# A change to a kernel

A Trainium2 kernel in Tile for eight cores. Each change is traced through the code before it is run; then its result is given, and at the end why.

## The inputs

From the reference program:

~~~python
D_MODEL = 2048
BATCH = 1
SEQ = 512
DEPTH = 2
CHUNK = 64
N_MEM = 256
N_EVEN = (DEPTH + 1) // 2
N_ODD = DEPTH // 2
EPS = 1e-6
A_HEADS = 8
A_HEAD_DIM = 128
A_WIDTH = A_HEADS * A_HEAD_DIM
A_CONV = 4
B_HEADS = 8
B_QK_DIM = 64
B_QK_WIDTH = B_HEADS * 2 * B_QK_DIM
B_V_DIM = 2 * B_QK_DIM
B_WIDTH = B_HEADS * B_V_DIM
Q_BLOCK = 128
ROPE_THETA = 10000.0
C_WIDTH = D_MODEL
C_CONV = 3
M_HEADS = 4
M_HEAD_DIM = 128
M_WIDTH = M_HEADS * M_HEAD_DIM
AB_SIZES = (3 * A_WIDTH, A_WIDTH, A_HEADS, A_HEADS, B_QK_WIDTH, B_QK_WIDTH, B_WIDTH, B_WIDTH)
AB_IN = 4 * A_WIDTH + 2 * A_HEADS + 2 * B_QK_WIDTH + 2 * B_WIDTH
AB_OUT = A_WIDTH + B_WIDTH
kernel_name = 'hybrid_gdn_diffattn_shortconv_trunk'
_drawn_inputs = setup_float32
def setup_float32(seed: int = 0) -> dict:
    key = jax.random.key(0)
    ks = jax.random.split(key, 22)
    f32 = jnp.float32
    def normal(k, shape, scale):
        return jax.random.normal(k, shape, f32) * scale
    def gain(k, shape):
        return 1.0 + normal(k, shape, 0.05)
    dt = jnp.exp(jax.random.uniform(ks[10], (N_EVEN, A_HEADS), f32, math.log(1e-3), math.log(1e-1)))
    return {
        'x': normal(ks[0], (BATCH, SEQ, D_MODEL), 1.0),
        'mem': normal(ks[1], (BATCH, N_MEM, D_MODEL), 1.0),
        'norm_pre': gain(ks[2], (DEPTH, D_MODEL)),
        'norm_post': gain(ks[3], (DEPTH, D_MODEL)),
        'xattn_norm_pre': gain(ks[4], (DEPTH, D_MODEL)),
        'xattn_norm_post': gain(ks[5], (DEPTH, D_MODEL)),
        'mem_norm': gain(ks[6], (DEPTH, D_MODEL)),
        'ab_w_in': normal(ks[7], (N_EVEN, D_MODEL, AB_IN), D_MODEL ** -0.5),
        'a_conv': normal(ks[8], (N_EVEN, A_CONV, 3 * A_WIDTH), A_CONV ** -0.5),
        'a_A_log': jnp.log(jax.random.uniform(ks[9], (N_EVEN, A_HEADS), f32, 1.0, 16.0)),
        'a_dt_bias': jnp.log(jnp.expm1(dt)),
        'a_out_norm': gain(ks[11], (N_EVEN, A_HEAD_DIM)),
        'b_lambda': normal(ks[12], (N_EVEN, 4, B_QK_DIM), 0.1),
        'b_out_norm': gain(ks[13], (N_EVEN, B_V_DIM)),
        'ab_w_out': normal(ks[14], (N_EVEN, AB_OUT, D_MODEL), AB_OUT ** -0.5),
        'c_w_in': normal(ks[15], (N_ODD, D_MODEL, 4 * C_WIDTH), D_MODEL ** -0.5),
        'c_conv': normal(ks[16], (N_ODD, C_CONV, C_WIDTH), C_CONV ** -0.5),
        'c_w_out': normal(ks[17], (N_ODD, C_WIDTH, D_MODEL), C_WIDTH ** -0.5),
        'm_w_q': normal(ks[18], (DEPTH, D_MODEL, 2 * M_WIDTH), D_MODEL ** -0.5),
        'm_w_kv': normal(ks[19], (DEPTH, D_MODEL, 2 * M_WIDTH), D_MODEL ** -0.5),
        'm_w_o': normal(ks[20], (DEPTH, M_WIDTH, D_MODEL), M_WIDTH ** -0.5),
    }
def setup_float32(seed=0):
    import zlib
    import numpy as np
    out = dict(_drawn_inputs(seed))
    spreads = {}
    factors = {}
    for name, (base, spread) in spreads.items():
        noise = np.random.default_rng([zlib.crc32(name.encode()), seed]).standard_normal(out[name].shape)
        drawn = base * np.exp(spread * noise) if base else spread * noise
        out[name] = jnp.asarray(drawn.astype(out[name].dtype))
    for name, factor in factors.items():
        out[name] = (out[name] * factor).astype(out[name].dtype)
    return out
def setup_inputs():
    return {k: jnp.asarray(v).astype(jnp.bfloat16) for k, v in setup_float32(0).items()}
~~~

## The kernel

This version passes the check below. Parts that the changes do not touch are left out, as marked.

~~~python
import math
import ml_dtypes
import numpy as np
import concourse.bass as bass
from concourse import mybir
BF = mybir.dt.bfloat16
F32 = mybir.dt.float32
ALU = mybir.AluOpType
ACT = mybir.ActivationFunctionType
AX = mybir.AxisListType
P = 128
T = 512
D = 2048
NM = 256
# ... lines 15 to 17 left out
GROUPS = [list(range(8))]
# ... lines 19 to 53 left out
    for lv in range(7):
        s = 1 << lv
        same = (i[:, None] // (2 * s)) == (i[None, :] // (2 * s))
# ... lines 57 to 72 left out
def kernel(tc, ins, outs):
    nc = tc.nc
    V, S, G, PE, SP = nc.vector, nc.scalar, nc.gpsimd, nc.tensor, nc.sync
# ... lines 76 to 82 left out
    def dram(nm):
        t = ins[nm]
        return t.tensor if hasattr(t, "tensor") else t
    with (
        tc.sbuf_pool(name="wp", bufs=1) as wp,
        tc.sbuf_pool(name="ap", bufs=1) as ap,
        tc.sbuf_pool(name="sp", bufs=2) as sp,
# ... lines 90 to 92 left out
    ):
        def gd(shape=None, dt=F32, name="gd"):
            return gdp.tile(shape or [P, T], dt, tag="gd", name=name)
        def pj(shape=None, dt=F32, name="pj"):
            return pjp.tile(shape or [P, T], dt, tag="pj", name=name)
        def st(shape=None, dt=F32, name="st"):
            return stp.tile(shape or [P, T], dt, tag="st", name=name)
        ipc = tc.sbuf_pool(name="ip", bufs=1)
        ip = ipc.__enter__()
        S.preload_act_table_set("natural_log_exp_and_others")
        h0g = ap.tile([P, 16, T], BF, tag="gat", bufs=2, name="h0g")
        xv = ins["x"][0].rearrange("(t p) f -> t p f", p=P)
        xt = [ip.tile([P, D], BF, name="xt%d" % t) for t in range(4)]
        idt = ap.tile([P, P], BF, name="idt")
        gx = ap.tile([P, 16], BF, name="gx")
        gm = ap.tile([P, 2, 16], BF, name="gm")
        gr = ip.tile([P, P], BF, name="gr")
        gr2 = ap.tile([P, P], BF, name="gr2")
        V.memset(gr[:], 0.0)
        V.memset(gr2[:], 0.0)
# ... lines 113 to 118 stand in the diff
                out=gr[4 * s : 4 * s + 4, :],
                in_=ins["a_conv"][0, :, bass.ds(pid * 128 + s * 1024, 128)],
            )
        SP.dma_start(out=xt[2][:], in_=xv[2])
        SP.dma_start(out=xt[3][:], in_=xv[3])
        ident = idt[:]
# ... lines 125 to 128 left out
        i2048 = ap.tile([P, P], BF, name="i2048")
# ... lines 130 to 139 left out
        segoff = dict(ka=1024, qa=0, va=2048, qb=4112, kb=4112 + 1024, vb=4112 + 2048, za=3072, zb=4112 + 3072)
        wseg = {}
        wbg = wp.tile([P, 16, 16], BF, name="wbg")
        def load_seg(t, a, s):
            SP.dma_start(out=t[:, :, a, :], in_=wv[:, :, bass.ds(pid * 128 + segoff[s], 128)])
            wseg[s] = t[:, :, a, :]
# ... lines 146 to 154 stand in the diff
        cb = ap.tile([P, cb_np.shape[1]], BF, name="cb")
        SP.dma_start(out=cb[:], in_=cb_dram[:, :])
        load_seg(wbig[1], 1, "qb")
        for nm, base in (("norm_post", 0), ("xattn_norm_pre", 4), ("xattn_norm_post", 8)):
            SP.dma_start(out=gr2[base : base + 4, :], in_=ins[nm].rearrange("l (a f) -> (l a) f", f=P))
        SP.dma_start(out=gr2[14:16, :], in_=ins["norm_pre"][1:2, bass.ds(pid * 256, 256)].rearrange("l (a f) -> (l a) f", f=P))
        SP.dma_start(out=gr2[20:21, :], in_=ins["a_out_norm"][:, :])
        SP.dma_start(out=gr2[21:22, :], in_=ins["b_out_norm"][:, :])
        SP.dma_start(out=gr2[64:70, :], in_=ins["c_conv"][0].rearrange("j (a f) -> (j a) f", f=P))
        load_seg(wbig[2], 0, "kb")
        xin = ap.tile([P, 4, 256], BF, name="xin")
        SP.dma_start(out=xin[:], in_=ins["x"][0].rearrange("(t p) f -> p t f", p=P)[:, :, bass.ds(pid * 256, 256)])
        load_seg(wbig[2], 1, "vb")
        lpb = ap.tile([P, 256], BF, name="lpb")
        SP.dma_start(out=lpb[:], in_=bass.AP(tensor=dram("b_lambda"), offset=0, ap=[[0, P], [1, 256]]))
        load_seg(wbig[3], 0, "za")
        load_seg(wbig[3], 1, "zb")
        SP.dma_start(out=gm[:], in_=ins["mem_norm"].rearrange("l (p k) -> p l k", k=16))
        mt = ap.tile([P, 2, 16 * NM], BF, tag="gat", bufs=2, name="mt")
        memT = mt[:, 0].rearrange("p (k t) -> p k t", k=16)
        xm = mt[:, 1].rearrange("p (t d) -> p t d", t=2)
        SP.dma_start(out=xm, in_=ins["mem"][0].rearrange("(t p) f -> p t f", p=P))
        wkv, wq, wo, wout = {}, {}, {}, {}
# ... lines 178 to 180 left out
        wout["ab"] = wp.tile([P, 16, 256], BF, name="wo_ab")
        SP.dma_start(out=wout["ab"][:], in_=ins["ab_w_out"][0].rearrange("(k p) c -> p k c", p=P))
        def load_q(l, pool):
            wq[l] = pool.tile([P, 16, 2, P], BF, name="wq%d" % l)
            wo[l] = pool.tile([P, 4, 256], BF, name="wo%d" % l)
            res = []
            for a in range(2):
                res.append(SP.dma_start(
                    out=wq[l][:, :, a, :],
                    in_=ins["m_w_q"][l].rearrange("(k p) c -> p k c", p=P)[:, :, bass.ds((pid // 2) * 128 + a * 512, 128)],
                ))
            res.append(SP.dma_start(out=wo[l][:], in_=ins["m_w_o"][l].rearrange("(k p) c -> p k c", p=P)))
            return res
# ... lines 194 to 199 left out
        def after(dma, other, why):
            tc.add_manual_dep(
                dma.ins, other.ins.name,
                mybir.DependencyInfo(mybir.DependencyClass.Sync, mybir.DependencyReason.DATA), reason=why,
            )
        def gather(dst, src, pat="R p f -> S p R f", stream=None):
            with tc.collective(replica_groups=GROUPS, shared_outs=[dst], sems=1, stream=stream) as cc:
                (recv,) = cc.sems
                cc.remote_dma_broadcast_einops(dst, src, remote_sem=recv, repeat=pat)
                cc.wait_inc(recv, 16, acquire=[dst])
        def rsqrt(out, in_, lnscale=None, scale=1.0):
            S.activation(out, in_, ACT.Ln, bias=kb_t[: out.shape[0], 0:1], scale=scale)
            S.activation(out, out, ACT.Exp, scale=-0.5, bias=kb_t[: out.shape[0], 1:2] if lnscale else 0.0)
        def silu(out, z, e):
            S.activation(e, z, ACT.Exp, scale=-1.0)
            V.tensor_scalar(e, e, 1e18, 1.0, ALU.min, ALU.add)
            S.activation(e, e, ACT.Ln)
            S.activation(e, e, ACT.Exp, scale=-1.0)
            V.tensor_tensor(out, z, e, ALU.mult)
        man = tc.manual_schedule(engines={mybir.EngineType.PE, mybir.EngineType.Activation, mybir.EngineType.DVE})
        man.__enter__()
        ss = ap.tile([P, 8], F32, name="ss")
        rt = ap.tile([P, 8], F32, name="rt")
# ... lines 223 to 247 stand in the diff
        def rowcast(name, r, n):
            b = sp.tile([P, 4, P], F32, tag="fa", name="rb_" + name)
            V.tensor_copy(b[:, :n, :], r.unsqueeze(2).to_broadcast([P, n, P]))
            ps = st(name="rps_" + name)
            for t in range(n):
                PE.matmul(ps[:, t * P : t * P + P], b[:, t, :], IDF, start=True, stop=True)
            o = ap.tile([P, n * P], F32, name="row_" + name)
            V.tensor_copy(o[:], ps[:, : n * P])
            return o
        gtb = ap.tile([P, P], BF, name="gtb")
        cdg = ap.tile([P, 18, P], BF, name="cdg")
# ... lines 259 to 261 left out
        def conv_diag(seg):
            V.tensor_tensor(
                cdg[:, 4 * seg : 4 * seg + 4, :], ident.unsqueeze(1).to_broadcast([P, 4, P]),
                gtb[:, 4 * seg : 4 * seg + 4].unsqueeze(2).to_broadcast([P, 4, P]), ALU.mult,
            )
# ... lines 267 to 269 left out
        xo = ap.tile([P, 2, 2, 256], F32, name="xo")
# ... lines 271 to 283 left out
        def gain(nm, l, ft):
            b = {"norm_post": 0, "xattn_norm_pre": 4, "xattn_norm_post": 8, "norm_pre": 12}[nm]
            c = b + 2 * l + ft
            return gt[:, c : c + 1]
        ipc.__exit__(None, None, None)
        gpc = tc.sbuf_pool(name="gp", bufs=1, reuse_waits="tile")
        gp = gpc.__enter__()
        todo, pending = [], []
# ... lines 292 to 294 left out
        live = set()
# ... lines 296 to 312 left out
        def step():
            for it in list(pending):
                if next(it, "end") == "end":
                    pending.remove(it)
# ... lines 317 to 330 left out
                e = sp.tile([P, T], F32, tag="th", name="th_" + s)
# ... lines 332 to 342 left out
                sq = sp.tile([P, T], BF, tag="sq", name="sq_" + s)
# ... lines 344 to 347 left out
                rn = sp.tile([P, T], F32, tag="fb", name="rn_" + s)
# ... lines 349 to 356 left out
            def run(ps):
                e = sp.tile([P, T], F32, tag="th", name="th_" + s)
                S.activation(e[:], ps[:], ACT.Exp, scale=-1.0)
                yield
                V.tensor_scalar(e[:], e[:], 1e18, 1.0, ALU.min, ALU.add)
                S.activation(e[:], e[:], ACT.Ln)
                S.activation(e[:], e[:], ACT.Exp, scale=-1.0)
                yield
                zs = gp.tile([P, T], BF, name="zs_" + s)
                V.tensor_tensor(zs[:], ps[:], e[:], ALU.mult)
                live.discard(s)
                zT[s] = zs
            return run
        rT = {}
        def st_rope(s):
            def run(ps):
# ... lines 373 to 378 left out
                t1 = sp.tile([P, T], BF, tag="t1", name="t1_" + s)
                G.tensor_tensor(t1[:], raw[:], C("cos"), ALU.mult)
                yield
                t2 = sp.tile([P, T], BF, tag="t2", name="t2_" + s)
# ... lines 383 to 402 left out
        queue("qb", st_rope("qb"))
        queue("kb", st_rope("kb"))
# ... lines 405 to 438 stand in the diff
        V.tensor_single_scalar(gs[:, 6, :], gs[:, 5, :], 1.0, ALU.add)
        beta = gp.tile([P, 4], F32, name="beta")
        V.reciprocal(beta[:], gs[:, 6, :])
        gb = sp.tile([P, 4, P], F32, tag="fb", name="gb")
# ... lines 443 to 449 stand in the diff
        drow = gd([P, 4, P], name="drow")
        for n in range(4):
            PE.matmul(drow[:, n, :], gb[:, n, :], U, start=True, stop=True)
# ... lines 453 to 476 stand in the diff
            PE.matmul(gps[:, n, :], kT[:, n * P : (n + 1) * P], kT[:, n * P : (n + 1) * P], start=True, stop=True)
# ... lines 478 to 480 left out
        S.activation(edec[:], dec[:, 0:4], ACT.Exp)
# ... lines 482 to 484 left out
        S.activation(er[:], drow[:], ACT.Exp)
# ... lines 486 to 488 left out
        S.activation(kds[:], dl[:], ACT.Exp)
        kbs = gp.tile([P, 4], F32, name="kbs")
# ... lines 491 to 497 stand in the diff
        N = gp.tile([P, 4, P], BF, name="N")
        S.copy(N[:], ntp[:])
        i4 = ident.unsqueeze(1).to_broadcast([P, 4, P])
# ... lines 501 to 514 left out
        omask(2, V)
# ... lines 516 to 522 stand in the diff
        lm = gp.tile([P, 6], F32, name="lm")
        NLAM = lm[:, 5:6]
        def lam_prep():
# ... lines 526 to 529 left out
            S.activation(lm[:, 2:4], lm[:, 0:2], ACT.Exp)
# ... lines 531 to 536 stand in the diff
            if lv == 6:
                own_shard()
            if lv == 4:
                ktp = st([P, 4, P], BF, name="ktp")
                for n in range(4):
                    PE.transpose(ktp[:, n, :], kT[:, n * P : (n + 1) * P], ident)
# ... lines 543 to 555 left out
        for lv in range(1, 7):
# ... lines 557 to 588 left out
        obt = gp.tile([P, T], F32, name="obt")
        def attn(qt):
# ... lines 591 to 608 left out
            dg = sp.tile([P, 2, P], BF, tag="dga", name="dga")
# ... lines 610 to 615 left out
            at = sp.tile([P, 4, P], BF, tag="at", name="at")
# ... lines 617 to 620 left out
            for kt in range(qt + 1):
                PE.matmul(obs[:], vb[:, kt, :], at[:, kt, :], start=kt == 0, stop=kt == qt)
            V.tensor_copy(obt[:, qt * P : qt * P + P], obs[:])
        v2 = sT["va"]
        rhs, kd, AT, qd = late["rhs"], late["kd"], late["AT"], late["qd"]
        vtp = st([P, 4, P], BF, name="vtp")
# ... lines 627 to 633 stand in the diff
            ups = gd([P, 2, 2, P], name="ups")
            for n in range(2):
                PE.matmul(ups[:, n, :, :], Pm[h][:, n, :], rhs[:, 2 * h + n, :, :], start=True, stop=True)
            if h:
# ... lines 638 to 644 stand in the diff
        S.copy(St[:, 0, :], sps[:])
        mps = gd([P, 2, P], name="mps")
# ... lines 647 to 649 left out
        for n in (1, 2):
            V.scalar_tensor_tensor(MT[:, n - 1, :], ident, cd[:, n : n + 1], mps[:, n - 1, :], ALU.mult, ALU.subtract)
        wps = gd([P, 4, P], name="wps")
        for n in range(4):
# ... lines 654 to 660 stand in the diff
            PE.matmul(sps[:], kd[:, n, :], uw[:, n, 0, :], start=True, stop=False)
            PE.matmul(sps[:], MT[:, n - 1, :], St[:, n - 1, :], start=False, stop=True)
            S.copy(St[:, n, :], sps[:])
            step()
        ops = gd([P, 4, P], name="ops")
# ... lines 666 to 669 left out
        oat = gp.tile([P, T], BF, name="oat")
        S.copy(oat[:], ops[:].rearrange("p n f -> p (n f)"))
        step()
        yg = ap.tile([P, 2, 2, 8, 256], BF, tag="gat", bufs=2, name="yg")
        def finish(i, H, o, z):
            q = slice(H * 256, H * 256 + 256)
            ops, zs = o[:, q], zT[z][:, q]
            sq = sp.tile([P, 256], BF, tag="sq", name="sqo%d" % i)
            S.activation(sq[:], ops, ACT.Square)
            yz = sp.tile([P, 256], BF, tag="yzf", name="yz%d" % i)
            V.scalar_tensor_tensor(yz[:], ops, gab[:, i : i + 1], zs, ALU.mult, ALU.mult)
            yield
            ps = st([P, 256], name="on%d" % i)
            PE.matmul(ps[:], i128[:], sq[:], start=True, stop=True)
            ro = sp.tile([P, 256], F32, tag="rof", name="ro%d" % i)
            rsqrt(ro[:], ps[:])
            yield
# ... lines 687 to 712 stand in the diff
        for l in range(2):
            G.tensor_tensor(wkv[l][:], wkv[l][:], gm[:, l, :].unsqueeze(2).to_broadcast([P, 16, P]), ALU.mult)
        for j in range(4):
            for t in range(2):
# ... lines 717 to 921 stand in the diff
~~~

## The check

Each version is built for the chip and then run in the instruction-level simulator with its race detector on. The run must end, and the outputs must be finite and agree with the reference within bounds. A version can fail by a data race, a semaphore race, a deadlock, NaN or inf, wrong values, a read of memory that it has not written, or a refusal by the build. The simulator fills memory that was never written with NaN and refuses most reads of bytes that still belong to an earlier tile. Tile gives a tile its slot at its first write; tiles of one tag take their slots in the order in which the code first writes them, while other ready work may be reordered; a deadlock over slots is found when the kernel is built.

## Change 1, to the kernel above

~~~diff
--- before.py
+++ after.py
@@ -113,6 +113,9 @@
         SP.dma_start(out=xt[0][:], in_=xv[0])
         SP.dma_start(out=idt[:], in_=id_dram[:, :])
         SP.dma_start(out=gx[:], in_=ins["norm_pre"][0].rearrange("(p k) -> p k", k=16))
+        agl = ap.tile([P, 2], BF, name="agl")
+        S.dma_start(out=agl[:, 0:1], in_=bass.AP(tensor=dram("a_A_log"), offset=0, ap=[[0, P], [1, 1]]))
+        S.dma_start(out=agl[:, 1:2], in_=bass.AP(tensor=dram("a_dt_bias"), offset=0, ap=[[0, P], [1, 1]]))
         SP.dma_start(out=xt[1][:], in_=xv[1])
         for s in range(3):
             SP.dma_start(
@@ -146,9 +149,6 @@
         wbig = [wp.tile([P, 16, 2, P], BF, tag="wbig", bufs=4, name="wab%d" % n) for n in range(4)]
         load_seg(wbig[0], 0, "ka")
         SP.dma_start(out=wbg[:], in_=wv[:, :, 4096:4112])
-        agl = ap.tile([P, 2], BF, name="agl")
-        SP.dma_start(out=agl[:, 0:1], in_=bass.AP(tensor=dram("a_A_log"), offset=0, ap=[[0, P], [1, 1]]))
-        SP.dma_start(out=agl[:, 1:2], in_=bass.AP(tensor=dram("a_dt_bias"), offset=0, ap=[[0, P], [1, 1]]))
         load_seg(wbig[0], 1, "qa")
         SP.dma_start(out=cf[:], in_=u_dram[:, :])
         load_seg(wbig[1], 0, "va")
@@ -223,25 +223,44 @@
         gxf = ap.tile([P, 4], F32, name="gxf")
         junk = ip.tile([P, D], BF, name="junk")
         junkv = ip.tile([P, D], BF, name="junkv")
+        lam = ap.tile([P, 10], F32, name="lam")
+        pv = nc.vector.partition_id()
         kt_a = [gd(name="xka%d" % j) for j in range(4)]
+        dgs = [ip.tile([P, P], BF, name="dg%d" % t) for t in range(4)]
+        def xstat(t):
+            rsqrt(rt[:, t : t + 1], ss[:, t : t + 1], scale=1.0 / D)
+        def xsq(t):
+            S.activation(junk[:], xt[t][:], ACT.Square, accum_out=ss[:, t : t + 1])
+        def xdiag(t):
+            V.tensor_scalar(dgs[t][:], ident, rt[:, t : t + 1], None, ALU.mult)
+        def xgroup(t, j):
+            tp = (pj if j % 2 else st)([P, 4, P], name="xtp")
+            for k in range(4):
+                PE.matmul(tp[:, k, :], xt[t][:, 4 * j + k :: 16], dgs[t][:], start=True, stop=True)
+            return tp
+        def xevac(t, j, tp):
+            V.tensor_tensor(
+                h0g[:, 4 * j : 4 * j + 4, t * P : t * P + P], tp[:],
+                gx[:, 4 * j : 4 * j + 4].unsqueeze(2).to_broadcast([P, 4, P]), ALU.mult,
+            )
+        S.activation(lam[:, 6:7], agl[:, 0:1], ACT.Exp)
+        xsq(0)
+        xstat(0)
+        xsq(2)
+        xdiag(0)
+        V.tensor_tensor_reduce(junkv[:], xt[1][:], xt[1][:], 1.0, 0.0, ALU.mult, ALU.add, ss[:, 1:2])
+        xstat(1)
+        xstat(2)
+        xsq(3)
+        xstat(3)
         for t in range(4):
-            if t == 0:
-                V.tensor_tensor_reduce(junkv[:], xt[t][:], xt[t][:], 1.0, 0.0, ALU.mult, ALU.add, ss[:, 0:1])
-            else:
-                S.activation(junk[:], xt[t][:], ACT.Square, accum_out=ss[:, t : t + 1])
-            rsqrt(rt[:, t : t + 1], ss[:, t : t + 1], scale=1.0 / D)
-            dg = ip.tile([P, P], BF, name="dg%d" % t)
-            V.tensor_scalar(dg[:], ident, rt[:, t : t + 1], None, ALU.mult)
+            tps = [xgroup(t, j) for j in range(3)]
             for k in range(4):
-                PE.matmul(kt_a[k][:, t * P : t * P + P], xt[t][:, 12 + k :: 16], dg[:], start=True, stop=True)
+                PE.matmul(kt_a[k][:, t * P : t * P + P], xt[t][:, 12 + k :: 16], dgs[t][:], start=True, stop=True)
             for j in range(3):
-                tp = (pj if j % 2 else st)([P, 4, P], name="xtp")
-                for k in range(4):
-                    PE.matmul(tp[:, k, :], xt[t][:, 4 * j + k :: 16], dg[:], start=True, stop=True)
-                V.tensor_tensor(
-                    h0g[:, 4 * j : 4 * j + 4, t * P : t * P + P], tp[:],
-                    gx[:, 4 * j : 4 * j + 4].unsqueeze(2).to_broadcast([P, 4, P]), ALU.mult,
-                )
+                xevac(t, j, tps[j])
+                if j == 0 and t < 3:
+                    xdiag(t + 1)
         V.tensor_copy(gxf[:], gx[:, 12:16])
         for k in range(4):
             S.activation(h0g[:, 12 + k, :], kt_a[k][:], ACT.Copy, scale=gxf[:, k : k + 1])
@@ -405,34 +424,38 @@
         queue("vb", st_vb)
         queue("za", st_gate("za"))
         queue("zb", st_gate("zb"))
+        dtb = gp.tile([P, 1], F32, name="dtb")
+        V.tensor_copy(dtb[:], agl[:, 1:2])
+        V.tensor_single_scalar(lam[:, 7:8], lam[:, 6:7], -1.0, ALU.mult)
+        NEGA = lam[:, 7:8]
         fill(16)
         step()
+        conv_diag(0)
         bgp = st([P, 4, 16], name="bgp")
-        for t in range(4):
+        def bg(t):
             for k in range(16):
                 PE.matmul(bgp[:, t, :], h0g[:, k, t * P : t * P + P], wbg[:, k, :], start=k == 0, stop=k == 15)
+        bg(0)
+        bg(1)
         step()
-        conv_diag(0)
-        lam = gp.tile([P, 10], F32, name="lam")
-        S.activation(lam[:, 6:7], agl[:, 0:1], ACT.Exp)
+        bg(2)
+        bg(3)
         bga = gp.tile([P, 4, 16], F32, name="bga")
         V.tensor_copy(bga[:], bgp[:])
-        V.tensor_single_scalar(lam[:, 7:8], lam[:, 6:7], -1.0, ALU.mult)
-        NEGA = lam[:, 7:8]
-        dtb = gp.tile([P, 1], F32, name="dtb")
-        V.tensor_copy(dtb[:], agl[:, 1:2])
-        pv = nc.vector.partition_id()
         bt = gp.tile([P, 4], F32, name="bt")
         gt4 = gp.tile([P, 4], F32, name="gt4")
+        V.tensor_copy(gt4[:].unsqueeze(2), bga[:, :, bass.ds(pv + 8, 1)])
         V.tensor_copy(bt[:].unsqueeze(2), bga[:, :, bass.ds(pv, 1)])
-        V.tensor_copy(gt4[:].unsqueeze(2), bga[:, :, bass.ds(pv + 8, 1)])
         gs = gp.tile([P, 8, 4], F32, name="gs")
         V.tensor_scalar(gs[:, 0, :], gt4[:], dtb[:], None, ALU.add)
+        step()
+        fill(16)
         S.activation(gs[:, 1, :], gs[:, 0, :], ACT.Abs)
         S.activation(gs[:, 2, :], gs[:, 1, :], ACT.Exp, scale=-1.0)
         S.activation(gs[:, 3, :], gs[:, 2, :], ACT.Ln, bias=1.0)
         S.activation(gs[:, 5, :], bt[:], ACT.Exp, scale=-1.0)
-        step()
+        ka_it, qa_it = pending
+        next(ka_it)
         V.scalar_tensor_tensor(gs[:, 4, :], gs[:, 0, :], 0.0, gs[:, 3, :], ALU.max, ALU.add)
         gl = gp.tile([P, 4], F32, name="gl")
         V.tensor_scalar(gl[:], gs[:, 4, :], NEGA, None, ALU.mult)
@@ -443,7 +466,7 @@
         V.tensor_copy(gb[:], gl[:].unsqueeze(2).to_broadcast([P, 4, P]))
         bb = gp.tile([P, 4, P], BF, name="bb")
         V.tensor_copy(bb[:], beta[:].unsqueeze(2).to_broadcast([P, 4, P]))
-        fill(8)
+        next(ka_it)
         dps = st([P, 8], name="dps")
         PE.matmul(dps[:, 0:4], U, gl[:], start=True, stop=True)
         PE.matmul(dps[:, 4:8], onef[:], gl[:], start=True, stop=True)
@@ -453,24 +476,21 @@
         brow = gd([P, 4, P], name="brow")
         for n in range(4):
             PE.matmul(brow[:, n, :], bb[:, n, :], ident, start=True, stop=True)
-        step()
-        conv_diag(2)
+        next(qa_it)
         dec = gp.tile([P, 8], F32, name="dec")
         V.tensor_copy(dec[:], dps[:])
-        fill(7)
-        step()
         dd = sp.tile([P, 4, P], F32, tag="fa", name="dd")
         for n in range(4):
             V.tensor_scalar(dd[:, n, :], drow[:, n, :], dec[:, n : n + 1], 0.0, ALU.subtract, ALU.min)
-        step()
-        fill(1)
-        step()
         gam = gp.tile([P, 4, P], BF, name="gam")
         S.activation(gam[:], dd[:], ACT.Exp)
+        next(ka_it, None)
+        pending.remove(ka_it)
         gbt = gp.tile([P, 4, P], BF, name="gbt")
         V.tensor_tensor(gbt[:], brow[:], gam[:], ALU.mult)
         gbm = gp.tile([P, 4, P], BF, name="gbm")
         V.tensor_tensor(gbm[:], gbt[:], v4("strict4"), ALU.mult)
+        fill(4)
         kT = nT["ka"]
         gps = gd([P, 4, P], name="gps")
         for n in range(4):
@@ -491,7 +511,7 @@
         V.tensor_tensor(kbs[:], beta[:], edec[:], ALU.mult)
         gim = gp.tile([P, 4, P], BF, name="gim")
         G.tensor_tensor(gim[:], gam[:], v4("incl4"), ALU.mult)
-        fill(2)
+        fill(3)
         ntp = st([P, 4, P], BF, name="ntp")
         for n in range(4):
             PE.transpose(ntp[:, n, :], M[:, n, :], ident)
@@ -516,7 +536,7 @@
         for lv in (3, 4, 5, 6):
             omask(lv, G)
         step()
-        fill(8)
+        fill(2)
         Pm = [P0[:, 0:2, :], P0[:, 2:4, :]]
         Qm = [Q0[:, 0:2, :], Q0[:, 2:4, :]]
         late = {}
@@ -531,6 +551,8 @@
             V.tensor_tensor(lm[:, 4:5], lm[:, 2:3], lm[:, 3:4], ALU.subtract)
             V.tensor_scalar(lm[:, 5:6], lm[:, 4:5], LAM_INIT0, -1.0, ALU.add, ALU.mult)
         def extra(lv):
+            if lv == 1:
+                conv_diag(2)
             if lv == 3:
                 late_gains()
                 lam_prep()
@@ -627,7 +649,12 @@
         for n in range(4):
             PE.transpose(vtp[:, n, :], v2[:, n * P : (n + 1) * P], ident)
         V.tensor_tensor(rhs[:, :, 0, :], vtp[:], beta[:].unsqueeze(2).to_broadcast([P, 4, P]), ALU.mult)
-        step()
+        at = [iter(attn(qt)) for qt in range(4)]
+        def go(*its):
+            for it in its:
+                next(it, None)
+            step()
+        go()
         fill(4)
         uw = gp.tile([P, 4, 2, P], BF, name="uw")
         for h in range(2):
@@ -638,7 +665,7 @@
                 V.tensor_copy(uw[:, 2:4, :, :], ups[:])
             else:
                 S.copy(uw[:, 0:2, :, :], ups[:])
-        fill(4)
+        fill(8)
         St = gp.tile([P, 3, P], BF, name="St")
         sps = gd([P, P], name="sps")
         PE.matmul(sps[:], kd[:, 0, :], uw[:, 0, 0, :], start=True, stop=True)
@@ -654,7 +681,7 @@
             PE.matmul(wps[:, n, :], uw[:, n, 1, :], AT[:, n, :], start=True, stop=True)
         QW = gp.tile([P, 4, P], BF, name="QW")
         V.tensor_tensor(QW[:], qd[:], wps[:], ALU.subtract)
-        step()
+        go()
         for n in (1, 2):
             fill(3)
             sps = gd([P, P], name="sps")
@@ -687,26 +714,27 @@
             y = sp.tile([P, 256], BF, tag="yf%d" % i, name="y%d" % i)
             V.tensor_tensor(y[:], yz[:], ro[:], ALU.mult)
             gather(yg[:, H, i], y[:], stream="y%d" % i)
-        while todo:
+        fa = [iter(finish(0, H, oat, "za")) for H in range(2)]
+        fb = [iter(finish(1, H, obt, "zb")) for H in range(2)]
+        while len(todo) > 1:
+            go()
             fill(6)
-            step()
-        at = [iter(attn(qt)) for qt in range(4)]
-        def go(*its):
-            for it in its:
-                next(it, None)
-            step()
+        fill(4)
         go(at[0])
+        fill(4)
         go(at[1])
+        fill(4)
+        go(at[0])
+        fill(8)
+        go(at[2], at[1], at[0])
+        go(fa[0])
+        go(at[1])
+        go(fa[0], at[3])
+        go(at[2], fa[0], fa[1])
         while pending:
             step()
-        fa = [iter(finish(0, H, oat, "za")) for H in range(2)]
-        fb = [iter(finish(1, H, obt, "zb")) for H in range(2)]
-        go(fa[0], at[0])
-        go(at[2], fa[0], at[0])
-        go(at[1], fa[0], fa[1])
-        go(at[3], fa[1], at[1])
         go(fb[0], fa[1], at[2])
-        go(fb[0], at[3], at[2])
+        go(at[3], fb[0], fa[1])
         go(fb[0], at[3])
         for n in range(3):
             go(fb[1])
@@ -717,205 +745,296 @@
                 tp = st([P, 4, P], BF, name="mtp")
                 for k in range(4):
                     PE.transpose(tp[:, k, :], xm[:, t, 4 * j + k :: 16], ident)
-                if t:
-                    V.tensor_copy(memT[:, 4 * j : 4 * j + 4, t * P : t * P + P], tp[:])
-                else:
-                    S.copy(memT[:, 4 * j : 4 * j + 4, t * P : t * P + P], tp[:])
-        junk2 = wbig[0][:, 0:8].rearrange("p k a c -> p (k a c)")
-        junk3 = wbig[1][:, 0:8].rearrange("p k a c -> p (k a c)")
-        V.tensor_tensor_reduce(junk2, xm[:, 0, :], xm[:, 0, :], 1.0, 0.0, ALU.mult, ALU.add, ss[:, 4:5])
-        S.activation(junk3, xm[:, 1, :], ACT.Square, accum_out=ss[:, 5:6])
-        rsqrt(rt[:, 4:6], ss[:, 4:6], scale=1.0 / D)
-        rm = rowcast("m", rt[:, 4:6], 2)[:]
+                (V.tensor_copy if t else S.copy)(memT[:, 4 * j : 4 * j + 4, t * P : t * P + P], tp[:])
         kmem, vmem = {}, {}
         hm_v = nc.vector.partition_id() // 2
-        V.tensor_tensor(
-            cdg[:, 12:18, :], ident.unsqueeze(1).to_broadcast([P, 6, P]),
-            gtb[:, 64:70].unsqueeze(2).to_broadcast([P, 6, P]), ALU.mult,
-        )
-        def mem_kv(l):
+        half_pe = nc.tensor.partition_id() % 2
+        half_v = nc.vector.partition_id() % 2
+        for l in range(2):
+            kmem[l] = ap.tile([P, NM], BF, name="kmem%d" % l)
+            vmem[l] = ap.tile([P, 2, P], BF, name="vmem%d" % l)
+        gg = ap.tile([P, 8], F32, name="gg")
+        seq = [("norm_post", 0, "xattn_norm_pre", 0), ("xattn_norm_post", 0, "norm_pre", 1), ("norm_post", 1, "xattn_norm_pre", 1)]
+        for n, (pn, pl, qn, ql) in enumerate(seq):
+            for f in range(2):
+                V.tensor_tensor(gg[:, 2 * n + f : 2 * n + f + 1], gain(pn, pl, f), gain(qn, ql, f), ALU.mult)
+        gpc.__exit__(None, None, None)
+        lpc = tc.sbuf_pool(name="lp", bufs=1, reuse_waits="tile")
+        lp = lpc.__enter__()
+        def mem_stat():
+            jt = [sp.tile([P, 1024], BF, tag="fa", name="jt%d" % n) for n in range(2)]
+            for n in range(4):
+                t, h = n // 2, n % 2
+                q = xm[:, t, h * 1024 : h * 1024 + 1024]
+                if t:
+                    V.tensor_tensor_reduce(jt[1][:], q, q, 1.0, 0.0, ALU.mult, ALU.add, ss[:, 4 + n : 5 + n])
+                else:
+                    S.activation(jt[0][:], q, ACT.Square, accum_out=ss[:, 4 + n : 5 + n])
+            for t in range(2):
+                V.tensor_tensor(rt[:, 6 + t : 7 + t], ss[:, 4 + 2 * t : 5 + 2 * t], ss[:, 5 + 2 * t : 6 + 2 * t], ALU.add)
+            rsqrt(rt[:, 4:6], rt[:, 6:8], scale=1.0 / D)
+            return rowcast("m", rt[:, 4:6], 2)[:]
+        def mem_kv(l, rm):
             kps = gd([P, NM], name="kvp")
             for k in range(16):
                 PE.matmul(kps[:], wkv[l][:, k, :], memT[:, k, :], start=k == 0, stop=k == 15)
-            kvb = gp.tile([P, NM], BF, name="kvb%d" % l)
+            kvb = lp.tile([P, NM], BF, name="kvb%d" % l)
             V.tensor_tensor(kvb[:], kps[:], rm, ALU.mult)
-            kvg = gp.tile([P, 8, NM], BF, tag="kvg", name="kvg%d" % l)
+            kvg = lp.tile([P, 8, NM], BF, tag="kvg", name="kvg%d" % l)
             gather(kvg[:], kvb[:], stream="kv")
-            kmem[l] = ap.tile([P, NM], BF, name="kmem%d" % l)
-            vmem[l] = ap.tile([P, 2, P], BF, name="vmem%d" % l)
-            vT = gp.tile([P, NM], BF, name="vT%d" % l)
-            def select():
-                V.tensor_copy(kmem[l][:].unsqueeze(1), kvg[:, bass.ds(hm_v, 1), :])
-                V.tensor_copy(vT[:].unsqueeze(1), kvg[:, bass.ds(hm_v + 4, 1), :])
-                tp = st([P, 2, P], BF, name="vtp2")
-                for t in range(2):
-                    PE.transpose(tp[:, t, :], vT[:, t * P : t * P + P], ident)
-                S.copy(vmem[l][:], tp[:])
-            return select
-        sel0 = mem_kv(0)
-        man.__exit__(None, None, None)
-        sel0()
-        mem_kv(1)()
-        gpc.__exit__(None, None, None)
-        lpc = tc.sbuf_pool(name="lp", bufs=1, reuse_waits="tile")
-        lp = lpc.__enter__()
-        lp2 = lp
-        def stat(cc, sem, name, sq, dst):
+            return kvg
+        def mem_select(l, kvg):
+            vT = lp.tile([P, NM], BF, name="vT%d" % l)
+            V.tensor_copy(kmem[l][:].unsqueeze(1), kvg[:, bass.ds(hm_v, 1), :])
+            V.tensor_copy(vT[:].unsqueeze(1), kvg[:, bass.ds(hm_v + 4, 1), :])
+            tp = gd([P, 2, P], BF, name="vtp2")
+            for t in range(2):
+                PE.transpose(tp[:, t, :], vT[:, t * P : t * P + P], ident)
+            S.copy(vmem[l][:], tp[:])
+        def stat_row(name, sq):
             ps = st(name="st_" + name)
             for f in range(2):
                 PE.matmul(ps[0:1, 0:256], one[:, 0:1], sq[:, f, :], start=f == 0, stop=f == 1)
             row = sp.tile([1, 256], BF, tag="srow", name="row_" + name)
             V.tensor_copy(row[:], ps[0:1, 0:256])
-            cc.remote_dma_broadcast_einops(dst[:], row[:], remote_sem=sem, repeat="R p f -> S (R p) f")
-            cc.wait_inc(sem, 16, acquire=[dst[:]])
+            return row, ps
+        def stat_total(name, dst, ps):
             out = lp.tile([P, 256], F32, tag="rr", bufs=4, name="r_" + name)
             PE.matmul(ps[:, 256:512], i2048[0:8, :], dst[:], start=True, stop=True)
             rsqrt(out[:], ps[:, 256:512])
             return out
-        def boundary(name, H, ps, gpost, gnext, buf):
-            sq = sp.tile([P, 2, 256], BF, tag="sq", name="sq_" + name)
+        ROWS = "R p f -> S (R p) f"
+        res = {}
+        def boundary(key, n, H, gpost, gnext, buf):
+            ps = res["y", H]
+            sq = sp.tile([P, 2, 256], BF, tag="sq", name="sq_" + key)
             S.activation(sq[:], ps[:], ACT.Square)
-            yz = lp.tile([P, 2, 256], F32, tag="yz", bufs=2, name="yz_" + name)
+            row, pt = stat_row("s" + key, sq)
+            sd = lp.tile([8, 256], BF, tag="sd", bufs=4, name="sd_" + key)
+            gather(sd[:], row[:], ROWS, stream="s%d" % H)
+            ygn = lp.tile([P, 2, 256], BF, tag="ygn", bufs=2, name="ygn_" + key)
+            xgn = lp.tile([P, 2, 256], BF, tag="xgn", bufs=2, name="xgn_" + key)
             for f in range(2):
-                V.tensor_scalar(yz[:, f, :], ps[:, f, :], gpost(f), None, ALU.mult)
-            sd = [lp.tile([8, 256], BF, tag="sd", bufs=4, name="sd%d_%s" % (n, name)) for n in range(2)]
-            shared = [sd[0][:]] if buf is None else [sd[0][:], sd[1][:], buf[:, H].rearrange("p r f t -> p r (f t)")]
-            with tc.collective(replica_groups=GROUPS, shared_outs=shared, sems=len(shared), stream="h%d" % H) as cc:
-                s = stat(cc, cc.sems[0], "s" + name, sq, sd[0])
-                V.tensor_tensor(yz[:], yz[:], s[:].unsqueeze(1).to_broadcast([P, 2, 256]), ALU.mult)
-                V.tensor_tensor(xo[:, H], xo[:, H], yz[:], ALU.add)
-                if buf is None:
-                    return None
-                xs = lp.tile([P, 2, 256], BF, tag="xs", bufs=2, name="xs_" + name)
+                gc = gpost(f) if buf is None else gg[:, 2 * n + f : 2 * n + f + 1]
+                V.tensor_scalar(ygn[:, f, :], ps[:, f, :], gc, None, ALU.mult)
+            if buf is not None:
                 for f in range(2):
-                    V.tensor_scalar(xs[:, f, :], xo[:, H, f, :], gnext(f), None, ALU.mult)
-                cc.remote_dma_broadcast_einops(shared[2], xs[:].rearrange("p f t -> p (f t)"), remote_sem=cc.sems[1], repeat="R p f -> S p R f")
-                cc.wait_inc(cc.sems[1], 16, acquire=[shared[2]])
-                sq2 = sp.tile([P, 2, 256], BF, tag="sq", name="sr_" + name)
-                S.activation(sq2[:], xo[:, H], ACT.Square)
-                return stat(cc, cc.sems[2], "r" + name, sq2, sd[1])
-        half_pe = nc.tensor.partition_id() % 2
-        half_v = nc.vector.partition_id() % 2
+                    V.tensor_scalar(xgn[:, f, :], xo[:, H, f, :], gnext(f), None, ALU.mult)
+            yield
+            s = stat_total("s" + key, sd, pt)
+            sb = s[:].unsqueeze(1).to_broadcast([P, 2, 256])
+            xs = lp.tile([P, 2, 256], BF, tag="xs", bufs=2, name="xs_" + key)
+            if buf is None:
+                t2 = lp.tile([P, 2, 256], F32, tag="yz", bufs=2, name="t2_" + key)
+                V.tensor_tensor(t2[:], ygn[:], sb, ALU.mult)
+                V.tensor_tensor(xs[:], t2[:], xo[:, H], ALU.add)
+                res["x", H] = xs
+                return
+            t1 = ygn
+            V.tensor_tensor(t1[:], ygn[:], sb, ALU.mult)
+            V.tensor_tensor(xs[:], t1[:], xgn[:], ALU.add)
+            gather(buf[:, H].rearrange("p r f t -> p r (f t)"), xs[:].rearrange("p f t -> p (f t)"), stream="x%d" % H)
+            yz = lp.tile([P, 2, 256], F32, tag="yz", bufs=2, name="yz_" + key)
+            for f in range(2):
+                V.scalar_tensor_tensor(yz[:, f, :], ps[:, f, :], gpost(f), s[:], ALU.mult, ALU.mult)
+            V.tensor_tensor(xo[:, H], xo[:, H], yz[:], ALU.add)
+            sq2 = sp.tile([P, 2, 256], BF, tag="sq", name="sr_" + key)
+            S.activation(sq2[:], xo[:, H], ACT.Square)
+            row, pt = stat_row("r" + key, sq2)
+            sd = lp.tile([8, 256], BF, tag="sd", bufs=4, name="sr_" + key)
+            gather(sd[:], row[:], ROWS, stream="r%d" % H)
+            res["r", H] = lambda: stat_total("r" + key, sd, pt)
         def gbuf(name):
             return ap.tile([P, 2, 8, 2, 256], BF, tag="gat", bufs=2, name=name)
-        def xattn(l, xg, r, H):
+        def xattn(l, xg, H):
             qz = gd([P, 2, P], name="qz")
-            for a in range(2):
-                for k in range(16):
-                    rr, f = k // 2, k % 2
-                    PE.matmul(qz[:, a, :], wq[l][:, k, a, :], xg[:, H, rr, f, bass.ds(half_pe * 128, 128)], start=k == 0, stop=k == 15)
+            def qproj(a, ks):
+                for k in ks:
+                    PE.matmul(qz[:, a, :], wq[l][:, k, a, :], xg[:, H, k // 2, k % 2, bass.ds(half_pe * 128, 128)], start=k == 0, stop=k == 15)
+            r = res["r", H]()
             rh = r[:, bass.ds(half_v * 128, 128)]
+            qproj(0, range(16))
             qq = sp.tile([P, P], BF, tag="qq", name="qq")
             V.tensor_tensor(qq[:], qz[:, 0, :], rh, ALU.mult)
-            z = sp.tile([P, P], BF, tag="zx", name="zx")
-            V.tensor_tensor(z[:], qz[:, 1, :], rh, ALU.mult)
+            zq = gd([P, P], name="zq")
+            for k in range(16):
+                PE.matmul(zq[:], wq[l][:, k, 1, :], xg[:, H, k // 2, k % 2, bass.ds(half_pe * 128, 128)], start=k == 0, stop=k == 15)
+                if k == 7:
+                    ps = gd([P, NM], name="sx")
+                    PE.matmul(ps[:], qq[:], kmem[l][:], start=True, stop=True)
             sc = 128.0**-0.5
-            ps = gd([P, NM], name="sx")
-            PE.matmul(ps[:], qq[:], kmem[l][:], start=True, stop=True)
             mx = sp.tile([P, 4], F32, tag="mxx", name="mxx")
             V.reduce_max(mx[:, 0:1], ps[:], axis=AX.X)
             V.tensor_single_scalar(mx[:, 1:2], mx[:, 0:1], -sc, ALU.mult)
             pr = sp.tile([P, NM], BF, tag="prx", name="prx")
             S.activation(pr[:], ps[:], ACT.Exp, bias=mx[:, 1:2], scale=sc, accum_out=mx[:, 2:3])
+            z = sp.tile([P, P], BF, tag="zx", name="zx")
+            V.tensor_tensor(z[:], zq[:], rh, ALU.mult)
             V.reciprocal(mx[:, 3:4], mx[:, 2:3])
             V.tensor_scalar(pr[:], pr[:], mx[:, 3:4], None, ALU.mult)
+            th = sp.tile([P, P], F32, tag="thx", name="thx")
+            S.activation(th[:], z[:], ACT.Exp, scale=-1.0)
             tp = gd([P, 2, P], BF, name="ptx")
             for m in range(2):
                 PE.transpose(tp[:, m, :], pr[:, m * P : (m + 1) * P], ident)
+            V.tensor_scalar(th[:], th[:], 1e18, 1.0, ALU.min, ALU.add)
             at = sp.tile([P, 2, P], BF, tag="atx", name="atx")
             V.tensor_copy(at[:], tp[:])
-            th = sp.tile([P, P], F32, tag="thx", name="thx")
+            S.activation(th[:], th[:], ACT.Ln)
+            S.activation(th[:], th[:], ACT.Exp, scale=-1.0)
             zs = sp.tile([P, P], BF, tag="zsx", name="zsx")
-            silu(zs[:], z[:], th[:])
+            V.tensor_tensor(zs[:], z[:], th[:], ALU.mult)
             ops = gd([P, P], name="ox")
             for m in range(2):
                 PE.matmul(ops[:], vmem[l][:, m, :], at[:, m, :], start=m == 0, stop=m == 1)
             ox = sp.tile([P, P], BF, tag="oxs", name="oxs")
             V.tensor_tensor(ox[:], ops[:], zs[:], ALU.mult)
             og = lp.tile([P, 8, P], BF, tag="og", bufs=2, name="og")
-            gather(og[:], ox[:], stream="h%d" % H)
+            gather(og[:], ox[:], stream="o%d" % H)
+            yield
             po = pj([P, 2, 256], name="po")
             for c in range(2):
                 for h in range(4):
                     PE.matmul(po[:, c, :], wo[l][:, h, c * P : (c + 1) * P], og[:, 2 * h : 2 * h + 2, :].rearrange("p a f -> p (a f)"), start=h == 0, stop=h == 3)
-            return po
-        xg0 = gbuf("xg_x0")
-        r_x0, po0 = [], []
-        for H in range(2):
+            res["y", H] = po
+        def run(it):
+            next(it, None)
+        def gains(post, lp_, pre, lq):
+            return (lambda f: gain(post, lp_, f)), (lambda f: gain(pre, lq, f))
+        def w_out0(H):
             ps = pj([P, 2, 256], name="yo")
-            for i2 in (0, 1):
+            for i2 in range(2):
                 for c in range(2):
                     for r in range(8):
-                        src = yg[:, H, i2, r, :]
-                        PE.matmul(ps[:, c, :], wout["ab"][:, i2 * 8 + r, c * P : (c + 1) * P], src, start=i2 == 0 and r == 0 and c == 0, stop=i2 == 1 and r == 7 and c == 1)
-            r_x0.append(boundary("a0%d" % H, H, ps, lambda f: gain("norm_post", 0, f), lambda f: gain("xattn_norm_pre", 0, f), xg0))
-        for H in range(2):
-            po0.append(xattn(0, xg0, r_x0[H], H))
+                        PE.matmul(ps[:, c, :], wout["ab"][:, i2 * 8 + r, c * P : (c + 1) * P], yg[:, H, i2, r, :], start=i2 == 0 and r == 0 and c == 0, stop=i2 == 1 and r == 7 and c == 1)
+            res["y", H] = ps
+        xg0 = gbuf("xg_x0")
+        w_out0(0)
+        b0 = [boundary("a00", 0, 0, *gains("norm_post", 0, "xattn_norm_pre", 0), xg0), boundary("a01", 0, 1, *gains("norm_post", 0, "xattn_norm_pre", 0), xg0)]
+        run(b0[0])
+        w_out0(1)
+        run(b0[1])
+        run(b0[0])
+        rm = mem_stat()
+        run(b0[1])
+        kvg = mem_kv(0, rm)
+        mem_select(0, kvg)
+        x0 = [xattn(0, xg0, H) for H in range(2)]
+        run(x0[0])
+        run(x0[1])
         wc = {}
         cv = ins["c_w_in"][0].rearrange("(k p) c -> p k c", p=P)
         for s in (2, 0, 1, 3):
             wc[s] = wp.tile([P, 16, 256], BF, tag="wbig", bufs=4, name="wc%d" % s)
             SP.dma_start(out=wc[s][:], in_=cv[:, :, bass.ds(pid * 256 + s * 2048, 256)])
-        wout["c"] = lp.tile([P, 16, 256], BF, name="wo_c")
-        SP.dma_start(out=wout["c"][:], in_=ins["c_w_out"][0].rearrange("(k p) c -> p k c", p=P))
-        load_q(1, lp)
         xgc = gbuf("xg_c")
-        r_c = [boundary("x0%d" % H, H, po0[H], lambda f: gain("xattn_norm_post", 0, f), lambda f: gain("norm_pre", 1, f), xgc) for H in range(2)]
+        b1 = [boundary("x0%d" % H, 1, H, *gains("xattn_norm_post", 0, "norm_pre", 1), xgc) for H in range(2)]
+        run(x0[0])
+        run(b1[0])
+        run(x0[1])
+        run(b1[1])
+        run(b1[0])
+        kvg = mem_kv(1, rm)
+        run(b1[1])
+        mem_select(1, kvg)
+        cdg2 = lp.tile([P, 6, P], BF, name="cdg2")
+        V.tensor_tensor(
+            cdg2[:], ident.unsqueeze(1).to_broadcast([P, 6, P]),
+            gtb[:, 64:70].unsqueeze(2).to_broadcast([P, 6, P]), ALU.mult,
+        )
         ycg = gbuf("ycg")
         cu = lp.tile([P, 2, 2 + T], BF, name="cu")
         V.memset(cu[:, :, 0:2], 0.0)
-        for H in range(2):
-            r1 = r_c[H][:].unsqueeze(1).to_broadcast([P, 2, 256])
-            r1q = lp.tile([P, 256], F32, tag="r1q", bufs=2, name="r1q")
-            V.tensor_tensor(r1q[:], r_c[H][:], r_c[H][:], ALU.mult)
+        late_dma = []
+        def conv(H):
             pc = {}
-            for s in (2, 0, 1, 3):
+            def group(s):
                 pc[s] = gd([P, 2, 256], name="pc%d" % s)
                 for c in range(2):
                     for k in range(16):
-                        PE.matmul(pc[s][:, c, :], wc[s][:, k, c * P : c * P + P], xgc[:, H, k // 2, k % 2, :], start=k == 0, stop=k == 15)
+                        mm = PE.matmul(pc[s][:, c, :], wc[s][:, k, c * P : c * P + P], xgc[:, H, k // 2, k % 2, :], start=k == 0, stop=k == 15)
+                return mm
+            group(2)
+            yield
+            mm = group(0)
+            late_dma.append(mm)
+            r = res["r", H]()
+            r1 = r[:].unsqueeze(1).to_broadcast([P, 2, 256])
+            r1q = lp.tile([P, 256], F32, tag="r1q", bufs=2, name="r1q")
+            V.tensor_tensor(r1q[:], r[:], r[:], ALU.mult)
             cr = sp.tile([P, 2, 256], F32, tag="fa", name="cr")
             V.tensor_tensor(cr[:], pc[2][:], r1q[:].unsqueeze(1).to_broadcast([P, 2, 256]), ALU.mult)
             V.tensor_tensor(cu[:, :, 2 + H * 256 : 258 + H * 256], pc[0][:], cr[:], ALU.mult)
-            ps = pj([P, 2, 256], name="ccv")
-            for c in range(2):
-                for j in range(3):
-                    PE.matmul(ps[:, c, :], cdg[:, 12 + 2 * j + c, :], cu[:, c, H * 256 + j : H * 256 + j + 256], start=j == 0, stop=j == 2)
-            br = sp.tile([P, 2, 256], F32, tag="fb", name="br")
-            V.tensor_tensor(br[:], pc[1][:], r1, ALU.mult)
-            V.tensor_tensor(br[:], ps[:], br[:], ALU.mult)
+            yield
+            group(3)
             z = sp.tile([P, 2, 256], BF, tag="aa", name="zc")
             V.tensor_tensor(z[:], pc[3][:], r1, ALU.mult)
             th = sp.tile([P, 2, 256], F32, tag="th", name="thc")
             zs = sp.tile([P, 2, 256], BF, tag="raw", name="zsc")
             silu(zs[:], z[:], th[:])
+            zr = sp.tile([P, 2, 256], BF, tag="t2", name="zr")
+            V.tensor_tensor(zr[:], zs[:], r1, ALU.mult)
+            yield
+            group(1)
+            ps = pj([P, 2, 256], name="ccv")
+            for c in range(2):
+                for j in range(3):
+                    PE.matmul(ps[:, c, :], cdg2[:, 2 * j + c, :], cu[:, c, H * 256 + j : H * 256 + j + 256], start=j == 0, stop=j == 2)
+            br = sp.tile([P, 2, 256], F32, tag="fb", name="br")
+            V.tensor_tensor(br[:], pc[1][:], zr[:], ALU.mult)
             yc = sp.tile([P, 2, 256], BF, tag="t1", name="yc")
-            V.tensor_tensor(yc[:], br[:], zs[:], ALU.mult)
-            gather(ycg[:, H].rearrange("p r f t -> p r (f t)"), yc[:].rearrange("p f t -> p (f t)"), stream="h%d" % H)
-        xg1 = gbuf("xg_x1")
-        r_x1, po1 = [], []
-        for H in range(2):
+            V.tensor_tensor(yc[:], ps[:], br[:], ALU.mult)
+            gather(ycg[:, H].rearrange("p r f t -> p r (f t)"), yc[:].rearrange("p f t -> p (f t)"), stream="c%d" % H)
+        cg = [conv(H) for H in range(2)]
+        for n in range(4):
+            run(cg[0])
+        wout["c"] = lp.tile([P, 16, 256], BF, name="wo_c")
+        wl = [SP.dma_start(out=wout["c"][:], in_=ins["c_w_out"][0].rearrange("(k p) c -> p k c", p=P))]
+        wl += load_q(1, lp)
+        for d in wl:
+            after(d, late_dma[0], "behind the exchanges of the layer before")
+        def w_out1(H):
             ps = pj([P, 2, 256], name="yo1")
             for c in range(2):
                 for k in range(16):
                     PE.matmul(ps[:, c, :], wout["c"][:, k, c * P : (c + 1) * P], ycg[:, H, k // 2, k % 2, :], start=k == 0, stop=k == 15)
-            r_x1.append(boundary("a1%d" % H, H, ps, lambda f: gain("norm_post", 1, f), lambda f: gain("xattn_norm_pre", 1, f), xg1))
-        for H in range(2):
-            po1.append(xattn(1, xg1, r_x1[H], H))
+            res["y", H] = ps
+        xg1 = gbuf("xg_x1")
+        b2 = [boundary("a1%d" % H, 2, H, *gains("norm_post", 1, "xattn_norm_pre", 1), xg1) for H in range(2)]
+        x1 = [xattn(1, xg1, H) for H in range(2)]
+        b3 = [boundary("x1%d" % H, 3, H, *gains("xattn_norm_post", 1, "norm_pre", 1), None) for H in range(2)]
+        run(cg[1])
+        run(cg[1])
+        w_out1(0)
+        run(b2[0])
+        run(cg[1])
+        run(cg[1])
+        run(b2[0])
+        w_out1(1)
+        run(b2[1])
+        run(x1[0])
+        run(b2[1])
+        run(x1[0])
+        run(b3[0])
+        run(x1[1])
         ogf = ap.tile([P, 2, 2, 8, 256], BF, tag="gat", bufs=2, name="ogf")
-        for H in range(2):
-            boundary("x1%d" % H, H, po1[H], lambda f: gain("xattn_norm_post", 1, f), None, None)
-            xb = lp.tile([P, 2, 256], BF, tag="xs", bufs=2, name="xb")
-            V.tensor_copy(xb[:], xo[:, H])
+        def output(H):
+            run(b3[H])
+            xb = res["x", H]
             tp = gd([P, 2, 2, P], BF, name="otp2")
             for t in range(2):
                 for f in range(2):
                     PE.transpose(tp[:, t, f, :], xb[:, f, t * P : (t + 1) * P], ident)
             oo = sp.tile([P, 2, 256], BF, tag="t2", name="oo")
             V.tensor_copy(oo[:], tp[:].rearrange("p t f c -> p t (f c)"))
-            gather(ogf[:, H], oo[:], "R p t f -> S p t R f", stream="h%d" % H)
+            gather(ogf[:, H], oo[:], "R p t f -> S p t R f", stream="x%d" % H)
             SP.dma_start(
                 out=outs[0][0, H * 256 : H * 256 + 256, :].rearrange("(t p) f -> p t f", p=P),
                 in_=ogf[:, H].rearrange("p t r f -> p t (r f)"),
             )
+        output(0)
+        run(x1[1])
+        run(b3[1])
+        output(1)
+        man.__exit__(None, None, None)
         lpc.__exit__(None, None, None)
~~~

### Trace

1. Hunks in order.
 - `agl` loads move from the SP queue to the ACT queue, ahead of `xt[1]`.
 - Norm prologue: `lam` moves to `ap`, four `dgs` tiles; three x-groups (st, pj, st) are now filled before any evacuation.
 - Gate section: `bg` is split, `dtb` and `NEGA` come earlier, `ka_it, qa_it = pending` is stepped by hand, fill counts change, `conv_diag(2)` goes to `extra(1)`.
 - Attention: `at` is created earlier, go order is new, `fa` starts before `while pending`.
 - Tail: `gp` closes earlier, `kvb`, `kvg`, `vT` move to `lp`, `junk2/3` become `jt` (tag "fa"), `vtp2` moves from st to gd.
 - Boundary, xattn and conv become generators interleaved over H; streams s, x, r, o, c per H; tag "gat" order is unchanged in name; `man.__exit__` moves to the very end.

2. `agl`: two columns of a [P,2] tile, written by DMA and read by `S.activation(lam[:, 6:7], agl[:, 0:1], ACT.Exp)` and by `V.tensor_copy(dtb[:], agl[:, 1:2])`. Both DMAs precede the readers in the code, and Tile adds the waits. A plain load from ACT is legal HWDGE by the Trainium skill's DMA page. Closed.

3. Prologue statistics. Columns: `xsq(0)`, `xsq(2)`, `xsq(3)` write ss 0, 2, 3, and the tensor_tensor_reduce writes ss 1. `xstat` follows each column's writer. `xdiag(0)` comes before the loop and `xdiag(t + 1)` inside it for t = 0, 1, 2, so every dgs[t] is written before the matmuls of trip t.

4. PSUM capacity. Lines 90 to 92 are left out, so bank counts come from lifetimes. A PSUM tile is padded to a bank, and the Trainium skill's PSUM page gives 8 banks per partition.
 - gd: `kt_a = [gd(name="xka%d" % j) for j in range(4)]`; all four are written at t = 0 and read after the loop by `S.activation(h0g[:, 12 + k, :], kt_a[k][:], ...)`. So gd holds at least 4.
 - pj: `yo` of H = 0 is written by `w_out0(0)` and still read as `ps` in the second part of `b0[0]`, after `w_out0(1)` has written the second `yo`. So pj holds at least 2. In written order the earlier `po0` list held two at once as well.
 - st: what is left is at most 8 − 4 − 2 = 2.
 The prologue itself fills two st tiles (j = 0 and j = 2) before `xevac`, which two slots allow; trip t = 1 reuses them after the evacuations of t = 0, issued earlier.

5. Gate section. `ka_it, qa_it = pending` needs exactly two entries, and bare `next(ka_it)` needs enough yields. Lines 296 to 356 are left out, so that count cannot be formed here; no fault is charged to it.

6. Attention order. The old code advances each `at[qt]` three times. New: at[0] in the first go, the third, and `go(at[2], at[1], at[0])`; at[1] three; at[2] in that go, `go(at[2], fa[0], fa[1])`, `go(fb[0], fa[1], at[2])`; at[3] three, the last in `go(fb[0], at[3])`. Each finish has two yields and gets three advances. fb[0] reads obt columns 0 to 255 after at[0] and at[1] end. `zT["za"]` needs three steps of its gate; the three single-attention gos and the group go give four before `go(fa[0])`. After the loop, fills of 4+4+4+8 = 20 cover the 16 matmuls of zb. Consistent.

7. Tag "gat", two slots. h0g and mt come first, then yg in h0g's slot. xg0 is first written in the second part of `b0[0]`; by then `w_out0(1)` has issued the last yg read, while mt lives until `mem_kv(1, rm)`. Does xg0 have to take mt's slot? Slots come from the free pool, so yg's serves. xgc takes xg0's after both first parts of `x0`; ycg takes mt's after `mem_kv(1, rm)`; xg1 takes xgc's after cg[1] ends; ogf takes ycg's after `w_out1(1)`. No cycle here.

8. st lifetimes in the new boundary. `stat_row` does `ps = st(name="st_" + name)` and returns `row, ps`; `stat_total` later does `PE.matmul(ps[:, 256:512], i2048[0:8, :], dst[:], ...)` on the same tile, then `rsqrt(out[:], ps[:, 256:512])`. So a st tile stays owned across the yield, and across the lambda `res["r", H]`. Before the change both halves sat in one `stat` call.
 Running it:
 - `run(b0[0])`: st_sa00 takes slot 0.
 - `w_out0(1)`: pj only.
 - `run(b0[1])`: st_sa01 takes slot 1, and stays until the second part of b0[1].
 - `run(b0[0])`: total of sa00 frees slot 0; then `row, pt = stat_row("r" + key, sq2)` puts st_ra00 in slot 0, held until `r = res["r", H]()` in `x0[0]`.
 - `rm = mem_stat()`: ends in `rowcast("m", rt[:, 4:6], 2)`, which does `ps = st(name="rps_" + name)`, a third st tile.

9. Can that third tile get a slot? Slot 1 is released after the total of sa01, in the next statement `run(b0[1])`. Slot 0 is released in `run(x0[0])`, later still. Both releasing matmuls are on PE. Could PE run them ahead of `PE.matmul(ps[:, t * P : t * P + P], b[:, t, :], IDF, ...)`? `tc.manual_schedule` covers PE, Activation and DVE, and its exit now stands after `output(1)`, so PE keeps the written order. The rowcast matmul waits for a slot whose release sits behind it on PE: a cycle. Before, `rowcast("m", ...)` ran when no statistic tile was open.

10. Other st users. Around `b1` the same interleave has `mem_kv(1, rm)` between the parts, but that and `mem_select` use gd (`vtp2` was moved there), so two slots suffice. b2, x1 and b3 hold at most two st tiles: ra10 is consumed by `run(x1[0])` before the second part of `b2[1]`, and sx10 with ra11 are the only pair before `run(x1[1])`.

11. `mem_stat` data: jt is [P,1024] bf16, 2048 bytes, as wide as the other "fa" tiles; ss 4 to 7 are summed in pairs to rt 6 and 7, then rsqrt goes to rt 4 and 5. Correct values, if reached.

12. Forecast: the slot cycle of step 9 is fixed by program order and the 8-bank limit, on every schedule, and slot deadlocks are found at build. It should come before any run-time effect. The remaining uncertainty is the unprinted pool line and the exact meaning of the manual schedule. The expected result is a deadlock over the st slots at the rowcast in `mem_stat`.

Verdict before the run: it deadlocks (chance of passing: 10 in 100).

### Result

The version deadlocked.

~~~text
concourse.bass_interp.DeadlockException: Deadlock detected!
Tile rps_m_1436 (needed by I-1437, InstMatmult from kernel.py::272) is waiting for a slot of tag 'st' of pool 'st' (bufs=2); all of that tag's slots are held by st_ra00_1413, st_sa01_1378.
If the tiles on a line above must be live at the same time, raise bufs= for their tag or give some of them another tag.
Core 0, ins I-1438, InstMatmult from kernel.py::272 deadlocked waiting for instruction I-1437, InstMatmult from kernel.py::272 to start in instruction I-1438
Core 0, ins I-1440, InstTensorCopy from kernel.py::274 deadlocked waiting for instruction I-1437, InstMatmult from kernel.py::272 to complete in instruction I-1440
Core 0, ins I-1440, InstTensorCopy from kernel.py::274 deadlocked waiting for instruction I-1438, InstMatmult from kernel.py::272 to complete in instruction I-1440
Core 0, ins I-1442, InstMatmult from kernel.py::803 deadlocked waiting for instruction I-1438, InstMatmult from kernel.py::272 to start in instruction I-1442
Core 0, ins I-1443, InstActivation from kernel.py::211 deadlocked waiting for instruction I-1442, InstMatmult from kernel.py::803 to complete in instruction I-1443
Core 0, ins I-1444, InstActivation from kernel.py::212 deadlocked waiting for instruction I-1443, InstActivation from kernel.py::211 to complete in instruction I-1444
Core 0, ins I-1446, InstTensorTensor from kernel.py::834 deadlocked waiting for instruction I-1444, InstActivation from kernel.py::212 to complete in instruction I-1446
Core 0, ins I-1446, InstTensorTensor from kernel.py::834 deadlocked waiting for instruction I-1440, InstTensorCopy from kernel.py::274 to start in instruction I-1446
Core 0, ins I-1447, InstTensorTensor from kernel.py::835 deadlocked waiting for instruction I-1446, InstTensorTensor from kernel.py::834 to complete in instruction I-1447
Core 0, ins I-1451, InstRemoteDMABroadcastHostgenTriggerAnt from kernels/tile_own_09c93a91e4
~~~

## Trying a fix

Steps 8 and 9 found this fault. `rps_m_1436`, needed by I-1437, is the third `st` tile with `bufs=2`; `st_ra00_1413` and `st_sa01_1378` hold both slots until later PE work. The repair takes the rowcast in `mem_stat` off `st`; `gd` keeps the new order.

~~~diff
--- before.py
+++ after.py
@@ -265,8 +265,8 @@
         for k in range(4):
             S.activation(h0g[:, 12 + k, :], kt_a[k][:], ACT.Copy, scale=gxf[:, k : k + 1])
-        def rowcast(name, r, n):
+        def rowcast(name, r, n, bank=st):
             b = sp.tile([P, 4, P], F32, tag="fa", name="rb_" + name)
             V.tensor_copy(b[:, :n, :], r.unsqueeze(2).to_broadcast([P, n, P]))
-            ps = st(name="rps_" + name)
+            ps = bank(name="rps_" + name)
             for t in range(n):
                 PE.matmul(ps[:, t * P : t * P + P], b[:, t, :], IDF, start=True, stop=True)
@@ -774,5 +774,5 @@
                 V.tensor_tensor(rt[:, 6 + t : 7 + t], ss[:, 4 + 2 * t : 5 + 2 * t], ss[:, 5 + 2 * t : 6 + 2 * t], ALU.add)
             rsqrt(rt[:, 4:6], rt[:, 6:8], scale=1.0 / D)
-            return rowcast("m", rt[:, 4:6], 2)[:]
+            return rowcast("m", rt[:, 4:6], 2, gd)[:]
         def mem_kv(l, rm):
             kps = gd([P, NM], name="kvp")
~~~

The rowcast tile moves to `gd`, where `kvp` comes next anyway and no printed tile is live, so only the two statistic tiles remain in `st`. No space is added. Counted onward, every later stage holds at most two `st` tiles and two `pj` tiles. The main risk is a second fault in the reordered second layer or its exchanges, which the deadlock hid. Chance of passing: 72 in 100.

The patched version passed the check.

The pass confirms that the `st` cycle is gone and that it hid no second fault that the check sees; the patched version was not run on a chip. The patch cures the fault, keeps the place of `mem_stat` and adds no PE order. It gives up one `gd` slot while the rowcast runs. The statistic tiles still span the exchanges. Calling `mem_stat` before the first `run(b0[0])` would also avoid the overlap; no run tested that.

## Why change 1 failed

The deciding rule, from the message and Tile's slot rule, is that a tile gets a slot at its first write and frees it only after its last access. The manual schedule now ends after `output(1)`, so a release that needs a matmul written behind the waiting one on PE cannot come first. In the kernel before the change, `rowcast("m", ...)` ran before any boundary, and `stat` used its tile in one call.

On a chip. The build stops while the instructions are being ordered, so no program exists and nothing reaches a chip.

The trace in hindsight. Steps 8 and 9 decided it.

Step 9 is loose in "Both releasing matmuls are on PE": the last access of each tile is the Ln activation in `rsqrt`, on Activation, behind that PE matmul. The cycle stands.

Step 10 is false in "the only pair before `run(x1[1])`": st_ra10 and st_sa11 are also open together, from `run(b2[1])` to `run(x1[0])`. The limit of two still holds.

Step 4 gave two only as an upper bound, because the pool lines are left out; the message confirms `bufs=2`.

Step 5 says that lines 296 to 356 are left out, but a few of them, `step` among them, are printed. Its count, and in step 6 the yields of `attn` and the work of `fill`, still rested on left-out lines; the yields of `finish` and of the gate are printed. The patched version leaves those lines as they are, so they build and pass there.

Step 12 is too broad in "on every schedule": as step 9 says, the cycle needs the manual schedule, which keeps the total matmul of st_sa01 behind the rowcast matmul on PE.

To carry over. When straight-line calls become interleaved generators, list for each pool tag the tiles still open at every yield or stored lambda, add those that the code run in between opens, and compare with `bufs`. Under a manual schedule, check that neither a release nor anything it waits for stands behind the waiting instruction on the same engine.
